# A change to a kernel

A Trainium2 kernel in Tile. Each change is traced through the code before it is run; then its result is given, and at the end why.

## The inputs

From the reference program:

~~~python
D_MODEL = 1024
BATCH = 1
SEQ = 1024
DEPTH = 1
CHUNK = 64
D_MIX = D_MODEL
D_HGRN = D_MIX // 2
D_CONV = D_MIX - D_HGRN
HGRN_HEAD_DIM = 128
HGRN_HEADS = D_HGRN // HGRN_HEAD_DIM
CONV_WIDTH = 3
CONV_GROUPS = 8
EPS = 1e-6
IN_COLS = 4 * D_HGRN + 4 * D_CONV
kernel_name = "hgrn2_shortconv_parallel_hybrid"
_drawn_inputs = setup_inputs
def setup_inputs(seed: int = 0) -> dict:
    key = jax.random.key(seed)
    ks = jax.random.split(key, 9)
    f32 = jnp.float32
    x = jax.random.normal(ks[0], (BATCH, SEQ, D_MODEL), f32)
    norm_gain = 1.0 + 0.02 * jax.random.normal(ks[1], (DEPTH, D_MODEL), f32)
    w_in = jax.random.normal(ks[2], (DEPTH, D_MODEL, IN_COLS), f32) * D_MODEL ** -0.5
    lb_logits = 1.0 + 0.1 * jax.random.normal(ks[3], (DEPTH + 1, D_HGRN), f32)
    conv_w = jax.random.normal(ks[4], (DEPTH, CONV_WIDTH, D_CONV), f32) * CONV_WIDTH ** -0.5
    hgrn_norm_gain = 1.0 + 0.02 * jax.random.normal(ks[5], (DEPTH, D_HGRN), f32)
    conv_norm_gain = 1.0 + 0.02 * jax.random.normal(ks[6], (DEPTH, D_CONV), f32)
    w_out = jax.random.normal(ks[7], (DEPTH, D_MIX, D_MODEL), f32) * D_MIX ** -0.5
    final_norm_gain = 1.0 + 0.02 * jax.random.normal(ks[8], (D_MODEL,), f32)
    return {"x": x, "norm_gain": norm_gain, "w_in": w_in, "lb_logits": lb_logits,
            "conv_w": conv_w, "hgrn_norm_gain": hgrn_norm_gain,
            "conv_norm_gain": conv_norm_gain, "w_out": w_out,
            "final_norm_gain": final_norm_gain}
def setup_inputs(seed=0):
    import zlib
    import numpy as np
    out = dict(_drawn_inputs(seed))
    spreads = {}
    factors = {}
    for name, (base, spread) in spreads.items():
        noise = np.random.default_rng([zlib.crc32(name.encode()), seed]).standard_normal(out[name].shape)
        drawn = base * np.exp(spread * noise) if base else spread * noise
        out[name] = __import__('jax').numpy.asarray(drawn.astype(out[name].dtype))
    for name, factor in factors.items():
        out[name] = (out[name] * factor).astype(out[name].dtype)
    return out
~~~

## The kernel

This version passes the check below.

~~~python
import heapq
from contextlib import ExitStack
import concourse.bass as bass
import concourse.tile as tile
from concourse import mybir
from concourse.masks import make_identity
from concourse._compat import with_exitstack
F32 = mybir.dt.float32
F32R = mybir.dt.float32r
I32 = mybir.dt.int32
AF = mybir.ActivationFunctionType
ALU = mybir.AluOpType
PSUM = bass.MemoryType.PSUM
P = 128
D = 1024
S = 1024
NK = D // P
NT = S // P
W = 512
NH = 4
CH = 64
EPS = 1e-6
NWARM = 8
STEP = 18
NLAG = 40
AHEAD = 200
TLAG = 6
C_NG, C_HLB, C_CW, C_CG, C_HG = 0, 8, 16, 28, 32
NCOL = 36
A11, A12, A22, S1, S2, S3, S4 = range(7)
OPERAND = {"M1": (A11, "B11"), "M2": (A12, "B21"), "M3": (S4, "B22"), "M4": (A22, "T4"), "M5": (S1, "T1"),
           "M6": (S2, "T2"), "M7": (S3, "T3")}
ORDER = ["M1", "M5", "M2", "M6", "M3", "M4", "M7"]
ORDER0 = ["M1", "M2", "M5", "M4", "M6", "M3", "M7"]
class Stream:
    def __init__(self, nc):
        self.T, self.n, self.heap, self.seq = nc.tensor, 0, [], 0
    def mm(self, *args, **kw):
        self.T.matmul(*args, **kw)
        self.n += 1
        if self.heap and self.heap[0][0] <= self.n:
            heapq.heappop(self.heap)[2]()
    def later(self, delay, fn):
        heapq.heappush(self.heap, (self.n + delay, self.seq, fn))
        self.seq += 1
    def flush(self):
        while self.heap:
            heapq.heappop(self.heap)[2]()
@with_exitstack
def hybrid_block(ctx: ExitStack, tc: tile.TileContext, xT, x, wv, wpair, wout, cols, fgain, out):
    nc = tc.nc
    A, V, G, T = nc.scalar, nc.vector, nc.gpsimd, nc.tensor
    const = ctx.enter_context(tc.tile_pool(name="const", bufs=1))
    hip = ctx.enter_context(tc.tile_pool(name="hip", bufs=5))
    lop = ctx.enter_context(tc.tile_pool(name="lop", bufs=5))
    rawp = ctx.enter_context(tc.tile_pool(name="rawp", bufs=4))
    tpool = ctx.enter_context(tc.tile_pool(name="tpool", bufs=3))
    tmp = ctx.enter_context(tc.tile_pool(name="tmp", bufs=8))
    qk = ctx.enter_context(tc.tile_pool(name="qk", bufs=2))
    sm = ctx.enter_context(tc.tile_pool(name="sm", bufs=2))
    dram = ctx.enter_context(tc.tile_pool(name="dram", bufs=2, space=bass.MemoryType.DRAM))
    psa = ctx.enter_context(tc.tile_pool(name="psa", bufs=1, space=PSUM))
    psb = ctx.enter_context(tc.tile_pool(name="psb", bufs=4, space=PSUM))
    ctx.enter_context(tc.manual_schedule(engines={mybir.EngineType.PE, mybir.EngineType.SP}))
    pe = Stream(nc)
    BUFS = {"tmp": 8, "keep": 4, "cn": 3}
    def t512(name, tag="tmp"):
        return tmp.tile([P, W], F32, tag=tag, name=name, bufs=BUFS[tag])
    def bank_a(i, name):
        return psa.tile([P, W], F32, tag=f"ps{i}", name=name)
    def f32(ap):
        return ap.bitcast(F32)
    XH = const.tile([P, 7, 4, W], F32R, name="XH")
    XL = const.tile([P, 7, 4, W], F32R, name="XL")
    rst = const.tile([P, NT], F32, name="rst")
    vo = const.tile([P, NT, W], F32, name="vo")
    mb = const.tile([P, 4, S], F32, name="mb")
    col = const.tile([P, NCOL], F32, name="col")
    epsc = const.tile([P, 1], F32, name="epsc")
    ones = const.tile([P, 1], F32, name="ones")
    zeros = const.tile([P, 1], F32, name="zeros")
    ident = const.tile([P, P], F32, name="ident")
    pa = [bank_a(t, f"pv{t}") for t in range(4)]
    V.memset(zeros, 0.0)
    V.memset(epsc, EPS)
    V.memset(ones, 1.0)
    for _ in range(NWARM):
        T.matmul(pa[3][:, :P], zeros.to_broadcast([P, P]), zeros.to_broadcast([P, P]), start=True, stop=True)
    make_identity(nc, ident)
    x0 = {}
    def x_at(hf, k):
        return x0[k] if hf == 0 else mb[:, k % 4, (k // 4) * W:(k // 4 + 1) * W]
    def v_parts(hf, k):
        b = ((S2, S1), (S3, S4))[hf][k // 4]
        return XH[:, b, k % 4, :], XL[:, b, k % 4, :]
    wvs = {}
    def split(hi, lo, src, eng=V):
        A.copy(hi, src)
        eng.tensor_tensor(lo, src, f32(hi), op=ALU.subtract)
    def load_wv(k):
        if k < 4:
            hi, lo = XH[:, A22, k, :], XL[:, A22, k, :]
        else:
            hi = hip.tile([P, W], F32R, tag="hi", name=f"wvh{k}")
            lo = lop.tile([P, W], F32R, tag="lo", name=f"wvl{k}")
        raw = rawp.tile([P, W], F32, tag="raw", name=f"wv{k}")
        nc.sync.dma_start(raw, wv[k])
        split(hi, lo, raw)
        wvs[k] = hi, lo
    sqacc = []
    V_ORDER = [range(NK), [4, 5, 6, 7, 0, 1, 2, 3]]
    def load_x(hf, k):
        if hf == 0:
            x0[k] = t512(f"x0_{k}")
        at = x_at(hf, k)
        hi, lo = v_parts(hf, k)
        g = col[:, C_NG + k:C_NG + k + 1]
        nc.sync.dma_start(at, xT[k, :, hf * W:(hf + 1) * W])
        if hf == 0 and k == 0:
            nc.sync.dma_start(col, cols)
        A.activation(hi, at, AF.Copy, scale=g)
        V.scalar_tensor_tensor(lo, at, g, f32(hi), op0=ALU.mult, op1=ALU.subtract)
        if hf == 1:
            i = V_ORDER[1].index(k)
            sq = t512(f"sx{k}", "cn" if i < 3 else "keep") if i < 7 else qk.tile([P, W], F32, tag="kh", name="sx")
            with tc.high_priority(AHEAD):
                A.activation(sq, at, AF.Square)
                if i == 0:
                    sqacc.append(sq)
                else:
                    G.tensor_tensor(sqacc[0], sqacc[0], sq, op=ALU.add)
    ssx = const.tile([P, 4], F32, name="ssx")
    def row_sum(t):
        xr = vo[:, 2 * t:2 * t + 2, :]
        nc.sync.dma_start(xr, x[t * P:(t + 1) * P, :].rearrange("p (a c) -> p a c", c=W))
        A.activation(xr, xr, AF.Square, accum_out=ssx[:, t:t + 1])
    def stats(hf):
        src = ssx
        if hf == 1:
            src = psb.tile([P, 4], F32, tag="ps", name="pst")
            for t in range(4):
                T.matmul(src[:, t:t + 1], sqacc[0][:, t * P:(t + 1) * P], ones, start=True, stop=True)
        r = rst[:, 4 * hf:4 * hf + 4]
        with tc.high_priority(AHEAD):
            A.activation(r, src, AF.Sqrt, bias=epsc, scale=1.0 / D)
            V.reciprocal(r, r)
    def normalise(hf):
        pr = psb.tile([P, W], F32, tag="ps", name=f"pr{hf}")
        for t in range(4):
            T.transpose(pr[:, t * P:(t + 1) * P], rst[:, 4 * hf + t:4 * hf + t + 1].to_broadcast([P, P]), ident)
        for k in (0, 4, 1, 5, 2, 6, 3, 7):
            at = x_at(hf, k)
            with tc.high_priority(AHEAD):
                V.scalar_tensor_tensor(at, at, col[:, C_NG + k:C_NG + k + 1], pr, op0=ALU.mult, op1=ALU.mult)
    def split_a(b, eng, ks=range(4)):
        for k in ks:
            at = x_at(*{A11: (0, k), A12: (0, k + 4), A22: (1, k + 4)}[b])
            split(XH[:, b, k, :], XL[:, b, k, :], at, eng)
    SUMS = {S3: ((0, 0), (0, 0), (1, 0), ALU.subtract), S1: ((1, 0), (1, 0), (1, 4), ALU.add),
            S2: ((1, 4), (1, 4), (0, 0), ALU.subtract), S4: ((0, 4), (0, 4), (1, 4), ALU.subtract)}
    def x_sum(which, k, eng):
        (h0, k0), (h1, k1), (h2, k2), op = SUMS[which]
        eng.tensor_tensor(x_at(h0, k + k0), x_at(h1, k + k1), x_at(h2, k + k2), op=op)
    def split_sum(which, k):
        h0, k0 = SUMS[which][0]
        split(XH[:, which, k, :], XL[:, which, k, :], x_at(h0, k + k0))
    def v_mms(hf, tiles, k):
        xh, xl = v_parts(hf, k)
        wh, wl = wvs[k]
        for t, p_ in enumerate(tiles):
            c = slice(t * P, (t + 1) * P)
            pe.mm(p_, xh[:, c], wh, start=(k == V_ORDER[hf][0]), stop=False)
            pe.mm(p_, xh[:, c], wl, start=False, stop=False)
            pe.mm(p_, xl[:, c], wh, start=False, stop=(k == V_ORDER[hf][-1]))
    def v_out(hf, tiles):
        for t, p_ in enumerate(tiles):
            with tc.high_priority(AHEAD):
                A.activation(vo[:, 4 * hf + t, :], p_, AF.Copy, scale=rst[:, 4 * hf + t:4 * hf + t + 1])
    pe.later(7 * 12 + 6, lambda: normalise(0))
    for k in range(NK):
        load_wv(k)
        load_x(0, k)
        if 2 <= k < 6:
            row_sum(k - 2)
        if k == NK - 1:
            stats(0)
        v_mms(0, pa, k)
    for k in V_ORDER[1]:
        load_x(1, k)
    pe.later(34, lambda: stats(1))
    pe.later(47, lambda: normalise(1))
    pb = [psb.tile([P, W], F32, tag="ps", name=f"pv{t}") for t in range(4, 7)]
    mask = const.tile([P, P], F32, name="mask")
    G.memset(mask, 1.0)
    G.affine_select(out=mask, in_=mask, pattern=[[1, P]], compare_op=ALU.is_ge, fill=0.0, base=0,
                    channel_multiplier=-1)
    bones = const.tile([P, 2], F32, name="bones")
    G.memset(bones, 0.0)
    G.memset(bones[0:64, 0:1], 1.0 / 64)
    G.memset(bones[64:128, 1:2], 1.0 / 64)
    NS = 3
    scbuf = [const.tile([P, P], F32, name=f"sc{i}") for i in range(NS)]
    for s_ in scbuf:
        G.memset(s_, 0.0)
    lbt = const.tile([P, 4, NH], F32, name="lbt")
    l0, l1 = col[:, C_HLB:C_HLB + NH], col[:, C_HLB + NH:C_HLB + 2 * NH]
    V.tensor_tensor(lbt[:, 0], l0, l1, op=ALU.max)
    V.tensor_tensor(lbt[:, 1], l0, lbt[:, 0], op=ALU.subtract)
    V.tensor_tensor(lbt[:, 2], l1, lbt[:, 0], op=ALU.subtract)
    ex = const.tile([P, 2, NH], F32, name="ex")
    A.activation(ex, lbt[:, 1:3], AF.Exp)
    V.tensor_tensor(lbt[:, 3], ex[:, 0], ex[:, 1], op=ALU.add)
    V.reciprocal(lbt[:, 3], lbt[:, 3])
    lb = const.tile([P, NH], F32, name="lb")
    V.tensor_tensor(lb, ex[:, 0], lbt[:, 3], op=ALU.mult)
    oml = const.tile([P, NH], F32, name="oml")
    V.tensor_scalar(oml, lb, -1.0, 1.0, op0=ALU.mult, op1=ALU.add)
    noml = const.tile([P, NH], F32, name="noml")
    V.tensor_scalar(noml, oml, -1.0, None, op0=ALU.mult)
    npair = wpair.shape[0]
    wops = {}
    def prep(n):
        b = {}
        for name, i in (("b11", 0), ("b12", 1), ("b21", 3), ("b22", 2)):
            b[name] = rawp.tile([P, W], F32, tag="raw", name=f"{name}_{n}")
            nc.sync.dma_start(b[name], wpair[n, i])
        ops = {}
        def part(name, src):
            hi = hip.tile([P, W], F32R, tag="hi", name=f"h{name}_{n}")
            lo = lop.tile([P, W], F32R, tag="lo", name=f"l{name}_{n}")
            split(hi, lo, src)
            ops[name] = hi, lo
        def diff(name, a, b_, eng):
            t = tpool.tile([P, W], F32, tag="t", name=f"{name}_{n}")
            eng.tensor_tensor(t, a, b_, op=ALU.subtract)
            return t
        t = {}
        def operand(name):
            if name not in t:
                t[name] = {
                    "T1": lambda: diff("t1", b["b12"], b["b11"], G),
                    "T2": lambda: diff("t2", b["b22"], operand("T1"), V),
                    "T3": lambda: diff("t3", b["b22"], b["b12"], V),
                    "T4": lambda: diff("t4", b["b21"], operand("T2"), G),
                }.get(name, lambda: b[name.lower()])()
            return t[name]
        for step in ORDER0 if n == 0 else ORDER:
            part(OPERAND[step][1], operand(OPERAND[step][1]))
        wops[n] = ops
    def product(ps, a, w, first):
        wh_, wl_ = w
        more = {} if first else {"skip_group_check": True}
        for k in range(4):
            c = slice(k * P, (k + 1) * P)
            pe.mm(ps, wh_[:, c], XH[:, a, k, :], start=(first and k == 0), stop=False, **more)
            pe.mm(ps, wh_[:, c], XL[:, a, k, :], start=False, stop=False, **more)
            pe.mm(ps, wl_[:, c], XH[:, a, k, :], start=False, stop=(k == 3), **more)
    free = [1, 2, 3, 0]
    def pair(n, c11, c12, c22, c21, mid=None):
        ops = wops.pop(n)
        ib, id_, ia, ie = free
        free[:] = [ia, id_, ie, ib]
        def keep(name, ps):
            t = t512(f"{name}_{n}", "keep")
            with tc.high_priority(AHEAD):
                A.copy(t, ps)
            return t
        banks = {key: bank_a(i, f"p{key}_{n}") for key, i in (("b", ib), ("d", id_), ("a", ia), ("e", ie))}
        kept = {}
        for i, step in enumerate(ORDER0 if n == 0 else ORDER):
            key, first, name = {"M1": ("b", True, "m1"), "M2": ("a", True, None), "M3": ("d", False, None),
                                "M4": ("e", True, "m4"), "M5": ("d", True, "m5"), "M6": ("b", False, "u2"),
                                "M7": ("b", False, None)}[step]
            ps = banks[key]
            product(ps, OPERAND[step][0], ops[OPERAND[step][1]], first)
            if name is not None:
                kept[name] = keep(name, ps)
            if step == "M2":
                c11(ps, kept["m1"])
            elif step == "M3":
                c12(ps, kept["u2"])
            elif step == "M7":
                c22(ps, kept["m5"])
                c21(ps, kept["m4"])
            if i == 2 and n + 1 < npair:
                prep(n + 1)
            if step == "M6" and mid is not None:
                mid()
    def add(out_, ps, t):
        V.tensor_tensor(out_, ps, t, op=ALU.add)
    def head(h, n):
        gates = [None, None]
        gts = sm.tile([P, NT, 2], F32, tag="gt", name=f"gt{h}")
        qhs = [qk.tile([P, W], F32, tag="qh", name=f"qh{h}_{hf}") for hf in range(2)]
        lbc, omc, nomc = lb[:, h:h + 1], oml[:, h:h + 1], noml[:, h:h + 1]
        def forget(hf):
            def on(ps, t):
                nm = f"{h}_{hf}"
                s_ = t512(f"f{nm}")
                add(s_, ps, t)
                A.activation(s_, s_, AF.Sigmoid)
                kh = qk.tile([P, W], F32, tag="kh", name=f"kh{nm}")
                A.activation(kh, s_, AF.Identity, scale=nomc, bias=omc)
                A.activation(s_, s_, AF.Identity, scale=omc, bias=lbc)
                e = t512(f"e{nm}")
                for c0 in range(0, W, CH):
                    V.tensor_tensor_scan(e[:, c0:c0 + CH], s_[:, c0:c0 + CH], zeros.to_broadcast([P, CH]), 1.0, op0=ALU.mult,
                                         op1=ALU.add)
                ei = t512(f"ei{nm}")
                for c0 in range(0, W, W // 4):
                    V.reciprocal(ei[:, c0:c0 + W // 4], e[:, c0:c0 + W // 4])
                ev = e.rearrange("p (a b c) -> p a b c", b=2, c=CH)
                eiv = ei.rearrange("p (a b c) -> p a b c", b=2, c=CH)
                gt = gts[:, 4 * hf:4 * hf + 4]
                A.copy(gt, ev[:, :, :, CH - 1])
                G.tensor_tensor(kh, kh, ei, op=ALU.mult)
                khv = kh.rearrange("p (a b c) -> p a b c", b=2, c=CH)
                G.tensor_tensor(khv[:, :, 0, :], khv[:, :, 0, :], gt[:, :, 0:1].to_broadcast([P, 4, CH]), op=ALU.mult)
                G.tensor_tensor(ev[:, :, 0, :], ev[:, :, 0, :], eiv[:, :, 0, CH - 1:CH].to_broadcast([P, 4, CH]),
                                op=ALU.mult)
                gates[hf] = kh, e
            return on
        def query(hf):
            def on(ps, t):
                add(qhs[hf], ps, t)
            return on
        pair(n, forget(0), query(0), query(1), forget(1))
        for hf in range(2):
            V.tensor_tensor(qhs[hf], qhs[hf], gates[hf][1], op=ALU.mult)
        gg = sm.tile([P, NT - 1], F32, tag="gg", name=f"gg{h}")
        V.tensor_tensor(gg, gts[:, 0:NT - 1, 1], gts[:, 1:NT, 0], op=ALU.mult)
        kts, states, decayed = {}, {}, {}
        def scores(pr):
            hf, a = divmod(pr, 4)
            n_ = f"{h}_{pr}"
            kp, qp = gates[hf][0][:, a * P:(a + 1) * P], qhs[hf][:, a * P:(a + 1) * P]
            psc = psb.tile([P, 2, P], F32, tag="ps", name=f"psc{n_}")
            T.matmul(psc[:, 0], kp, qp, start=True, stop=True)
            T.transpose(psc[:, 1], kp, ident)
            kts[pr] = sm.tile([P, P], F32, tag="kt", name=f"kt{n_}", bufs=3)
            with tc.high_priority(AHEAD):
                A.copy(kts[pr], psc[:, 1])
                V.copy_predicated(scbuf[(h * NT + pr) % NS], mask.bitcast(I32), psc[:, 0])
        def combine(pr):
            hf, a = divmod(pr, 4)
            n_ = f"{h}_{pr}"
            qp = qhs[hf][:, a * P:(a + 1) * P]
            vp = vo[:, pr, h * P:(h + 1) * P]
            sc, state = scbuf[(h * NT + pr) % NS], states.get(pr)
            po = psb.tile([P, 2, P], F32, tag="ps", name=f"po{n_}")
            if pr < NT - 1:
                T.matmul(po[:, 1], kts[pr], vp, start=True, stop=True)
            if state is not None:
                T.matmul(po[:, 0], qp, state, start=True, stop=False)
            T.matmul(po[:, 0], sc, vp, start=(state is None), stop=True)
            if pr < NT - 1:
                st = sm.tile([P, P], F32, tag="state", name=f"st{n_}")
                g = gg[:, pr:pr + 1]
                with tc.high_priority(AHEAD):
                    if state is None:
                        V.tensor_scalar(st, po[:, 1], g, None, op0=ALU.mult)
                    else:
                        V.scalar_tensor_tensor(st, po[:, 1], g, decayed[pr], op0=ALU.mult, op1=ALU.add)
                states[pr + 1] = st
                if pr < NT - 2:
                    decayed[pr + 1] = sm.tile([P, P], F32, tag="dec", name=f"dec{n_}")
                    A.activation(decayed[pr + 1], st, AF.Copy, scale=gg[:, pr + 1:pr + 2])
            A.copy(vp, po[:, 0])
            sq = sm.tile([P, P], F32, tag="sq", name=f"sq{n_}", bufs=1)
            A.activation(sq, po[:, 0], AF.Square, accum_out=ssa[:, h, pr:pr + 1])
            if pr < NT - 1:
                pe.later(STEP if pr else STEP + 8, lambda: combine(pr + 1))
                if pr < NT - 2:
                    pe.later(1, lambda: scores(pr + 2))
            else:
                head_norm(h)
        pe.later(20, lambda: scores(0))
        pe.later(30, lambda: scores(1))
        pe.later(50, lambda: combine(0))
    ssa = const.tile([P, NH, NT], F32, name="ssa")
    def head_norm(h):
        s = ssa[:, h, :]
        A.activation(s, s, AF.Sqrt, bias=epsc, scale=1.0 / P)
        V.reciprocal(s, s)
        for hf in range(2):
            ov = vo[:, 4 * hf:4 * hf + 4, h * P:(h + 1) * P]
            G.tensor_tensor(ov, ov, s[:, 4 * hf:4 * hf + 4].unsqueeze(2).to_broadcast([P, 4, P]), op=ALU.mult)
    def conv_y(j, hf):
        return mb[:, j, hf * W:(hf + 1) * W]
    def conv_in(j, n):
        cw = [col[:, C_CW + 3 * j + i:C_CW + 3 * j + i + 1] for i in range(3)]
        us = [t512(f"us{j}_{hf}") for hf in range(2)]
        def conv(hf):
            y, cu = conv_y(j, hf), us[hf]
            A.activation(y, cu, AF.Copy, scale=cw[2])
            for i in (1, 2):
                V.scalar_tensor_tensor(y[:, i:], cu[:, :W - i], cw[2 - i], y[:, i:], op0=ALU.mult, op1=ALU.add)
                if hf == 1:
                    V.scalar_tensor_tensor(y[:, :i], us[0][:, W - i:], cw[2 - i], y[:, :i], op0=ALU.mult, op1=ALU.add)
        c1 = t512(f"c{j}_1")
        def on_c0(ps, t):
            c0 = t512(f"c{j}_0")
            add(c0, ps, t)
            V.tensor_tensor(us[0], us[0], c0, op=ALU.mult)
            conv(0)
        def on_u1(ps, t):
            add(us[1], ps, t)
            V.tensor_tensor(us[1], us[1], c1, op=ALU.mult)
        pair(n, lambda ps, t: add(us[0], ps, t), on_c0, lambda ps, t: add(c1, ps, t), on_u1)
        conv(1)
    def conv_out(j, n):
        cg = col[:, C_CG + j:C_CG + j + 1]
        def norm(hf, sq):
            pss = psb.tile([P, 2, 4], F32, tag="ps", name=f"pss{j}_{hf}")
            for t in range(4):
                T.matmul(pss[:, :, t], sq[:, t * P:(t + 1) * P], bones, start=True, stop=True)
            r2 = sm.tile([P, 2, 4], F32, tag="r2", name=f"r2{j}_{hf}")
            A.activation(r2, pss, AF.Sqrt, bias=epsc, scale=1.0)
            V.reciprocal(r2, r2)
            rows = dram.tile([2, 4, P], F32, tag="rows", name=f"rows{j}_{hf}")
            nc.sync.dma_start(rows.rearrange("g t p -> p (g t)"), r2.rearrange("p g t -> p (g t)"))
            rs2 = t512(f"rs2{j}_{hf}", "cn")
            for g in range(2):
                nc.sync.dma_start(rs2[g * 64:(g + 1) * 64, :],
                                  rows[g].rearrange("t p -> (t p)").partition_broadcast(64))
            y = conv_y(j, hf)
            V.scalar_tensor_tensor(y, y, cg, rs2, op0=ALU.mult, op1=ALU.mult)
        def on_b(hf):
            def on(ps, t):
                nm = f"{j}_{hf}"
                y = conv_y(j, hf)
                b = t512(f"b{nm}", "cn")
                add(b, ps, t)
                V.tensor_tensor(y, y, b, op=ALU.mult)
                A.activation(b, y, AF.Square)
                pe.later(NLAG, lambda: norm(hf, b))
            return on
        def on_z(hf):
            def on(ps, t):
                nm = f"{j}_{hf}"
                y = conv_y(j, hf)
                z = t512(f"z{nm}")
                add(z, ps, t)
                sg = t512(f"sg{nm}")
                A.activation(sg, z, AF.Sigmoid)
                G.tensor_tensor(z, z, sg, op=ALU.mult)
                zs[hf] = z
                if hf == 0:
                    G.tensor_tensor(y, y, z, op=ALU.mult)
            return on
        zs = [None, None]
        def on_b1(ps, t):
            on_b(1)(ps, t)
            y = conv_y(j, 1)
            G.tensor_tensor(y, y, zs[1], op=ALU.mult)
        pair(n, on_b(0), on_z(0), on_z(1), on_b1)
    place = {4: (A11, 0), 5: (A11, 2), 6: (A12, 0), 7: (A12, 2), 0: (S2, 0), 1: (S2, 2), 2: (S1, 0), 3: (S1, 2)}
    def mixed(part, k, hf):
        b, u = place[k]
        return part[:, b, u + hf, :]
    def conv_split():
        for k in range(4, 8):
            for hf in range(2):
                hi = mixed(XH, k, hf)
                A.copy(hi, conv_y(k - 4, hf))
                V.tensor_tensor(mixed(XL, k, hf), conv_y(k - 4, hf), f32(hi), op=ALU.subtract)
    def gate_a(i, n, mid=None):
        todo = []
        def on(j, hf):
            def on_(ps, t):
                z = t512(f"za{j}_{hf}")
                sg = qk.tile([P, W], F32, tag="kh", name=f"sga{j}_{hf}")
                add(z, ps, t)
                A.activation(sg, z, AF.Sigmoid)
                G.tensor_tensor(z, z, sg, op=ALU.mult)
                def channels():
                    pt = psb.tile([P, W], F32, tag="ps", name=f"pt{j}_{hf}")
                    for t_ in range(4):
                        T.transpose(pt[:, t_ * P:(t_ + 1) * P], vo[:, 4 * hf + t_, j * P:(j + 1) * P], ident)
                    V.scalar_tensor_tensor(z, pt, col[:, C_HG + j:C_HG + j + 1], z, op0=ALU.mult, op1=ALU.mult)
                    todo.append((j, hf, z))
                pe.later(1, channels)
            return on_
        pair(n, on(2 * i, 0), on(2 * i + 1, 0), on(2 * i + 1, 1), on(2 * i, 1), mid)
        return todo
    def a_split(todo):
        for j, hf, z in todo:
            hi = mixed(XH, j, hf)
            A.copy(hi, z)
            V.tensor_tensor(mixed(XL, j, hf), z, f32(hi), op=ALU.subtract)
    p7 = bank_a(0, "pv7")
    v_out(0, pa)
    tiles = pb + [p7]
    for i, k in enumerate(V_ORDER[1]):
        v_mms(1, tiles, k)
        if i == 0:
            prep(0)
            split_a(A11, V)
        if i == 2:
            split_a(A12, G)
        if i == 3:
            for k_ in range(4):
                x_sum(S3, k_, V)
                x_sum(S1, k_, V)
                split_sum(S1, k_)
        if i >= 4:
            split_a(A22, G, [k])
    v_out(1, tiles)
    for k in range(4):
        x_sum(S2, k, V)
        split_sum(S2, k)
        x_sum(S4, k, G)
        split_sum(S4, k)
    for k in range(4):
        split_sum(S3, k)
    wo = {}
    OUT_ORDER = [4, 5, 6, 7, 0, 1, 2, 3]
    def load_out(n, k):
        i = OUT_ORDER.index(k)
        if n == 1:
            hi, lo = [part[:, (S3, A22)[i // 4], i % 4, :] for part in (XH, XL)]
        elif i >= 5:
            hi, lo = [part[:, S4, i - 5, :] for part in (XH, XL)]
        else:
            hi = hip.tile([P, W], F32R, tag="hi", name=f"woh{k}")
            lo = lop.tile([P, W], F32R, tag="lo", name=f"wol{k}")
        raw = rawp.tile([P, W], F32, tag="raw", name=f"wo{n}_{k}")
        nc.sync.dma_start(raw, wout[n, k])
        split(hi, lo, raw)
        wo[n, k] = hi, lo
    for h in range(NH):
        head(h, 3 * h)
        conv_in(h, 3 * h + 1)
        conv_out(h, 3 * h + 2)
    first = gate_a(0, 12)
    def mid():
        conv_split()
        a_split(first)
        for k in OUT_ORDER[:5]:
            load_out(0, k)
    second = gate_a(1, 13, mid)
    for k in OUT_ORDER[5:]:
        load_out(0, k)
    ssr = const.tile([P, 2, NT], F32, name="ssr")
    rf = const.tile([P, NT], F32, name="rf")
    groups = [[0, 1]] + [[t] for t in range(2, NT)]
    jobs = [(0, g) for g in groups] + [(1, [t]) for t in range(NT)]
    xres, r0, r1 = {}, {}, {}
    ssl = const.tile([P, 1], F32, name="ssl")
    def out_mms(ps, slots, n, ks, c0=0, c1=W):
        for k in ks:
            hi, lo = wo[n, k]
            wh, wl = hi[:, c0:c1], lo[:, c0:c1]
            for p_, t in zip(ps, slots):
                p_ = p_[:, c0:c1]
                c = slice(t % 4 * P, (t % 4 + 1) * P)
                xh, xl = mixed(XH, k, t // 4)[:, c], mixed(XL, k, t // 4)[:, c]
                pe.mm(p_, xh, wh, start=(k == OUT_ORDER[0]), stop=False)
                pe.mm(p_, xh, wl, start=False, stop=False)
                pe.mm(p_, xl, wh, start=False, stop=(k == OUT_ORDER[-1]))
    def residual(i):
        if i < len(jobs):
            n, g = jobs[i]
            for t in g:
                xres[n, t] = t512(f"xo{n}_{t}")
                nc.sync.dma_start(xres[n, t], x[t * P:(t + 1) * P, n * W:(n + 1) * W])
    residual(0)
    residual(1)
    gf = [tpool.tile([P, W], F32, tag="t", name=f"gf{n}") for n in range(2)]
    for n in range(2):
        nc.sync.dma_start(gf[n], fgain[n * W:(n + 1) * W].partition_broadcast(P))
    for i, (n, g) in enumerate(jobs):
        last = i == len(jobs) - 1
        for c0, c1 in [(0, W // 2), (W // 2, W)] if last else [(0, W)]:
            ps = []
            for t in g:
                ps.append(bank_a(free[0], f"po{n}_{t}_{c0}"))
                free.append(free.pop(0))
            if i == 0:
                out_mms(ps, g, n, OUT_ORDER[:6])
                pe.flush()
                a_split(second)
                for k in range(NK):
                    load_out(1, OUT_ORDER[k])
                out_mms(ps, g, n, OUT_ORDER[6:])
            else:
                out_mms(ps, g, n, OUT_ORDER, c0, c1)
            for t, po in zip(g, ps):
                xr = xres[n, t]
                if c0 == 0:
                    if n == 0:
                        r0[t] = vo[:, t, :]
                    else:
                        r1[t] = t512(f"r1_{t}")
                r = (r0 if n == 0 else r1)[t][:, c0:c1]
                V.tensor_tensor(r, po[:, c0:c1], xr[:, c0:c1], op=ALU.add)
                A.activation(xr[:, c0:c1], r, AF.Square, accum_out=ssr[:, n, t:t + 1] if c0 == 0 else ssl)
                if n == 0:
                    G.tensor_tensor(r, r, gf[0], op=ALU.mult)
                elif last:
                    V.tensor_tensor(r, r, gf[1][:, c0:c1], op=ALU.mult)
        residual(i + 2)
        if n == 0:
            continue
        t = g[0]
        rc, ot = rf[:, t:t + 1], out[t * P:(t + 1) * P, :]
        y0, y1 = t512(f"y0_{t}", "keep"), t512(f"y1_{t}", "keep")
        V.tensor_tensor(rc, ssr[:, 0, t:t + 1], ssr[:, 1, t:t + 1], op=ALU.add)
        if last:
            V.tensor_scalar(rc, rc, 1.0 / D, EPS, op0=ALU.mult, op1=ALU.add)
            A.activation(rc, ssl, AF.Sqrt, bias=rc, scale=1.0 / D)
            V.reciprocal(rc, rc)
            V.tensor_scalar(y0, r0[t], rc, None, op0=ALU.mult)
            nc.sync.dma_start(ot[:, :W], y0)
            A.activation(y1[:, :W // 2], r1[t][:, :W // 2], AF.Copy, scale=rc)
            V.tensor_scalar(y1[:, W // 2:], r1[t][:, W // 2:], rc, None, op0=ALU.mult)
            nc.sync.dma_start(ot[:, W:], y1)
        else:
            A.activation(rc, rc, AF.Sqrt, bias=epsc, scale=1.0 / D)
            V.reciprocal(rc, rc)
            V.scalar_tensor_tensor(y1, r1[t], rc, gf[1], op0=ALU.mult, op1=ALU.mult)
            A.activation(y0, r0[t], AF.Copy, scale=rc)
            nc.sync.dma_start(ot[:, :W], y0)
            nc.sync.dma_start(ot[:, W:], y1)
    pe.flush()
_OUT_SHAPE = (1, S, D)
def _pack(inputs):
    import numpy as np
    x = np.asarray(inputs["x"])[0]
    w = np.asarray(inputs["w_in"])[0]
    wo = np.asarray(inputs["w_out"])[0]
    def blocks(c0, c1):
        def one(half, c):
            return w[half * W:(half + 1) * W, c:c + P].reshape(4, P, P).transpose(1, 0, 2).reshape(P, W)
        return np.stack([one(0, c0), one(0, c1), one(1, c1), one(1, c0)])
    pairs = []
    for h in range(NH):
        pairs.append((W + h * P, h * P))
        pairs.append((4 * W + h * P, 6 * W + h * P))
        pairs.append((5 * W + h * P, 7 * W + h * P))
    pairs += [(3 * W, 3 * W + P), (3 * W + 2 * P, 3 * W + 3 * P)]
    lb = np.asarray(inputs["lb_logits"]).reshape(2, NH, P).transpose(2, 0, 1).reshape(P, 2 * NH)
    cw = np.asarray(inputs["conv_w"])[0].reshape(3, 4, P).transpose(2, 1, 0).reshape(P, 12)
    ng = np.asarray(inputs["norm_gain"])[0].reshape(NK, P).T
    cg = np.asarray(inputs["conv_norm_gain"])[0].reshape(4, P).T
    hg = np.asarray(inputs["hgrn_norm_gain"])[0].reshape(4, P).T
    c = np.ascontiguousarray
    return {
        "xT": c(x.T.reshape(NK, P, S)),
        "x": c(x),
        "wv": c(w[:, 2 * W:3 * W].reshape(NK, P, W)),
        "wpair": c(np.stack([blocks(*p) for p in pairs])),
        "wout": c(np.stack([wo[:, :W].reshape(NK, P, W), wo[:, W:].reshape(NK, P, W)])),
        "cols": c(np.concatenate([ng, lb, cw, cg, hg], axis=1)),
        "fgain": c(np.asarray(inputs["final_norm_gain"])),
    }
def kernel(**inputs):
    import concourse.bacc as bacc
    from concourse.bass_utils import run_bass_kernel_spmd
    arrays = _pack(inputs)
    nc = bacc.Bacc("TRN2", target_bir_lowering=False, num_devices=1, dynamic_dma_scratch_size=256)
    args = [nc.dram_tensor(k, a.shape, mybir.dt.from_np(a.dtype), kind="ExternalInput").ap()
            for k, a in arrays.items()]
    out = nc.dram_tensor("out", (S, D), F32, kind="ExternalOutput").ap()
    with tile.TileContext(nc, schedule_with_timeline_sim=True) as tc:
        hybrid_block(tc, *args, out)
    r = run_bass_kernel_spmd(nc, [arrays], core_ids=[0])
    return r.results[0]["out"].reshape(_OUT_SHAPE)
~~~

## The check

Each version is built for the chip and then run in the instruction-level simulator with its race detector on. The run must end, and the outputs must be finite and agree with the reference within bounds. A version can fail by a data race, a semaphore race, a deadlock, NaN or inf, wrong values, a read of memory that it has not written, or a refusal by the build. The simulator fills memory that was never written with NaN and refuses most reads of bytes that still belong to an earlier tile. Tile gives a tile its slot at its first write; tiles of one tag take their slots in the order in which the code first writes them, while other ready work may be reordered; a deadlock over slots is found when the kernel is built. The race detector takes semaphore waits and drains, with what follows from them, as order. Queue order serves between TensorE's matmuls and transposes, except in the row-tile case below; on another engine it does not order a compute instruction's write after an earlier compute instruction's read, whatever the distance. It also counts as data races, when nothing orders them, two engines on one PSUM bank and 32-partition quadrant, reads included; two matmuls from different row tiles of one tiling mode into one bank and quadrant; and two Pool instructions in which different Q7 cores both read or both write the same 16 partitions, the cores being counted from each operand's start partition. A wait on an engine's compute instruction covers its earlier compute instructions. Most reads of SBUF or PSUM bytes last written under another tensor's name are refused, padding included.

## Change 1, to the kernel above

~~~diff
--- before.py
+++ after.py
@@ -22,7 +22,7 @@
 EPS = 1e-6
 NWARM = 8
 STEP = 18
-NLAG = 40
+NLAG = 30
 AHEAD = 200
 TLAG = 6
 C_NG, C_HLB, C_CW, C_CG, C_HG = 0, 8, 16, 28, 32
@@ -51,16 +51,16 @@
     nc = tc.nc
     A, V, G, T = nc.scalar, nc.vector, nc.gpsimd, nc.tensor
     const = ctx.enter_context(tc.tile_pool(name="const", bufs=1))
-    hip = ctx.enter_context(tc.tile_pool(name="hip", bufs=5))
-    lop = ctx.enter_context(tc.tile_pool(name="lop", bufs=5))
+    hip = ctx.enter_context(tc.tile_pool(name="hip", bufs=6))
+    lop = ctx.enter_context(tc.tile_pool(name="lop", bufs=6))
     rawp = ctx.enter_context(tc.tile_pool(name="rawp", bufs=4))
-    tpool = ctx.enter_context(tc.tile_pool(name="tpool", bufs=3))
     tmp = ctx.enter_context(tc.tile_pool(name="tmp", bufs=8))
     qk = ctx.enter_context(tc.tile_pool(name="qk", bufs=2))
     sm = ctx.enter_context(tc.tile_pool(name="sm", bufs=2))
     dram = ctx.enter_context(tc.tile_pool(name="dram", bufs=2, space=bass.MemoryType.DRAM))
     psa = ctx.enter_context(tc.tile_pool(name="psa", bufs=1, space=PSUM))
-    psb = ctx.enter_context(tc.tile_pool(name="psb", bufs=4, space=PSUM))
+    psb = ctx.enter_context(tc.tile_pool(name="psb", bufs=2, space=PSUM))
+    pst = ctx.enter_context(tc.tile_pool(name="pst", bufs=2, space=PSUM))
     ctx.enter_context(tc.manual_schedule(engines={mybir.EngineType.PE, mybir.EngineType.SP}))
     pe = Stream(nc)
     BUFS = {"tmp": 8, "keep": 4, "cn": 3}
@@ -107,7 +107,6 @@
         nc.sync.dma_start(raw, wv[k])
         split(hi, lo, raw)
         wvs[k] = hi, lo
-    sqacc = []
     V_ORDER = [range(NK), [4, 5, 6, 7, 0, 1, 2, 3]]
     def load_x(hf, k):
         if hf == 0:
@@ -120,32 +119,26 @@
             nc.sync.dma_start(col, cols)
         A.activation(hi, at, AF.Copy, scale=g)
         V.scalar_tensor_tensor(lo, at, g, f32(hi), op0=ALU.mult, op1=ALU.subtract)
-        if hf == 1:
-            i = V_ORDER[1].index(k)
-            sq = t512(f"sx{k}", "cn" if i < 3 else "keep") if i < 7 else qk.tile([P, W], F32, tag="kh", name="sx")
-            with tc.high_priority(AHEAD):
-                A.activation(sq, at, AF.Square)
-                if i == 0:
-                    sqacc.append(sq)
-                else:
-                    G.tensor_tensor(sqacc[0], sqacc[0], sq, op=ALU.add)
-    ssx = const.tile([P, 4], F32, name="ssx")
+    ssx = const.tile([P, 2, 4], F32, name="ssx")
+    ssy = const.tile([P, 4], F32, name="ssy")
     def row_sum(t):
         xr = vo[:, 2 * t:2 * t + 2, :]
         nc.sync.dma_start(xr, x[t * P:(t + 1) * P, :].rearrange("p (a c) -> p a c", c=W))
-        A.activation(xr, xr, AF.Square, accum_out=ssx[:, t:t + 1])
+        A.activation(xr, xr, AF.Square, accum_out=ssx[:, 0, t:t + 1])
+    def half_row_sum(i):
+        t, a = divmod(i, 2)
+        xr = t512(f"xr{i}", "keep" if i < 4 else "cn") if i < 7 else qk.tile([P, W], F32, tag="kh", name="xr7")
+        nc.sync.dma_start(xr, x[(4 + t) * P:(5 + t) * P, a * W:(a + 1) * W])
+        A.activation(xr, xr, AF.Square, accum_out=(ssy if a else ssx[:, 1])[:, t:t + 1])
     def stats(hf):
-        src = ssx
-        if hf == 1:
-            src = psb.tile([P, 4], F32, tag="ps", name="pst")
-            for t in range(4):
-                T.matmul(src[:, t:t + 1], sqacc[0][:, t * P:(t + 1) * P], ones, start=True, stop=True)
         r = rst[:, 4 * hf:4 * hf + 4]
         with tc.high_priority(AHEAD):
-            A.activation(r, src, AF.Sqrt, bias=epsc, scale=1.0 / D)
+            if hf == 1:
+                V.tensor_tensor(ssx[:, 1], ssx[:, 1], ssy, op=ALU.add)
+            A.activation(r, ssx[:, hf], AF.Sqrt, bias=epsc, scale=1.0 / D)
             V.reciprocal(r, r)
     def normalise(hf):
-        pr = psb.tile([P, W], F32, tag="ps", name=f"pr{hf}")
+        pr = pst.tile([P, W], F32, tag="t", name=f"pr{hf}")
         for t in range(4):
             T.transpose(pr[:, t * P:(t + 1) * P], rst[:, 4 * hf + t:4 * hf + t + 1].to_broadcast([P, P]), ident)
         for k in (0, 4, 1, 5, 2, 6, 3, 7):
@@ -185,11 +178,14 @@
         if k == NK - 1:
             stats(0)
         v_mms(0, pa, k)
-    for k in V_ORDER[1]:
+    for i, k in enumerate(V_ORDER[1]):
         load_x(1, k)
-    pe.later(34, lambda: stats(1))
-    pe.later(47, lambda: normalise(1))
-    pb = [psb.tile([P, W], F32, tag="ps", name=f"pv{t}") for t in range(4, 7)]
+        if 1 <= i < 5:
+            half_row_sum(2 * i - 2)
+            half_row_sum(2 * i - 1)
+    stats(1)
+    pe.later(24, lambda: normalise(1))
+    pb = [psb.tile([P, W], F32, tag="ps", name=f"pv{t}") for t in range(4, 6)]
     mask = const.tile([P, P], F32, name="mask")
     G.memset(mask, 1.0)
     G.affine_select(out=mask, in_=mask, pattern=[[1, P]], compare_op=ALU.is_ge, fill=0.0, base=0,
@@ -230,18 +226,18 @@
             lo = lop.tile([P, W], F32R, tag="lo", name=f"l{name}_{n}")
             split(hi, lo, src)
             ops[name] = hi, lo
-        def diff(name, a, b_, eng):
-            t = tpool.tile([P, W], F32, tag="t", name=f"{name}_{n}")
-            eng.tensor_tensor(t, a, b_, op=ALU.subtract)
+        def diff(name, a, b_):
+            t = pst.tile([P, W], F32, tag="t", name=f"{name}_{n}")
+            V.tensor_tensor(t, a, b_, op=ALU.subtract)
             return t
         t = {}
         def operand(name):
             if name not in t:
                 t[name] = {
-                    "T1": lambda: diff("t1", b["b12"], b["b11"], G),
-                    "T2": lambda: diff("t2", b["b22"], operand("T1"), V),
-                    "T3": lambda: diff("t3", b["b22"], b["b12"], V),
-                    "T4": lambda: diff("t4", b["b21"], operand("T2"), G),
+                    "T1": lambda: diff("t1", b["b12"], b["b11"]),
+                    "T2": lambda: diff("t2", b["b22"], operand("T1")),
+                    "T3": lambda: diff("t3", b["b22"], b["b12"]),
+                    "T4": lambda: diff("t4", b["b21"], operand("T2")),
                 }.get(name, lambda: b[name.lower()])()
             return t[name]
         for step in ORDER0 if n == 0 else ORDER:
@@ -255,7 +251,7 @@
             pe.mm(ps, wh_[:, c], XH[:, a, k, :], start=(first and k == 0), stop=False, **more)
             pe.mm(ps, wh_[:, c], XL[:, a, k, :], start=False, stop=False, **more)
             pe.mm(ps, wl_[:, c], XH[:, a, k, :], start=False, stop=(k == 3), **more)
-    free = [1, 2, 3, 0]
+    free = [2, 0, 3, 1]
     def pair(n, c11, c12, c22, c21, mid=None):
         ops = wops.pop(n)
         ib, id_, ia, ie = free
@@ -411,20 +407,33 @@
     def conv_out(j, n):
         cg = col[:, C_CG + j:C_CG + j + 1]
         def norm(hf, sq):
-            pss = psb.tile([P, 2, 4], F32, tag="ps", name=f"pss{j}_{hf}")
+            nm = f"{j}_{hf}"
+            pss = psb.tile([P, 2, 4], F32, tag="ps", name=f"pss{nm}")
             for t in range(4):
                 T.matmul(pss[:, :, t], sq[:, t * P:(t + 1) * P], bones, start=True, stop=True)
-            r2 = sm.tile([P, 2, 4], F32, tag="r2", name=f"r2{j}_{hf}")
+            r2 = sm.tile([P, 2, 4], F32, tag="r2", name=f"r2{nm}")
             A.activation(r2, pss, AF.Sqrt, bias=epsc, scale=1.0)
             V.reciprocal(r2, r2)
-            rows = dram.tile([2, 4, P], F32, tag="rows", name=f"rows{j}_{hf}")
-            nc.sync.dma_start(rows.rearrange("g t p -> p (g t)"), r2.rearrange("p g t -> p (g t)"))
-            rs2 = t512(f"rs2{j}_{hf}", "cn")
-            for g in range(2):
-                nc.sync.dma_start(rs2[g * 64:(g + 1) * 64, :],
-                                  rows[g].rearrange("t p -> (t p)").partition_broadcast(64))
-            y = conv_y(j, hf)
-            V.scalar_tensor_tensor(y, y, cg, rs2, op0=ALU.mult, op1=ALU.mult)
+            def to_rows():
+                prr = psb.tile([2 * 4, P], F32, tag="ps", name=f"prr{nm}")
+                T.transpose(prr, r2.rearrange("p g t -> p (g t)"), ident)
+                rr = sm.tile([2 * 4, P], F32, tag="rr", name=f"rr{nm}", bufs=1)
+                A.copy(rr, prr)
+                pe.later(8, lambda: store(rr))
+            def store(rr):
+                rows = dram.tile([2 * 4, P], F32, tag="rows", name=f"rows{nm}")
+                nc.sync.dma_start(rows, rr)
+                pe.later(16, lambda: load(rows))
+            def load(rows):
+                rs2 = t512(f"rs2{nm}", "cn")
+                for g in range(2):
+                    nc.sync.dma_start(rs2[g * 64:(g + 1) * 64, :],
+                                      rows[g * 4:(g + 1) * 4].rearrange("t p -> (t p)").partition_broadcast(64))
+                pe.later(16, lambda: scale(rs2))
+            def scale(rs2):
+                y = conv_y(j, hf)
+                V.scalar_tensor_tensor(y, y, cg, rs2, op0=ALU.mult, op1=ALU.mult)
+            pe.later(14, to_rows)
         def on_b(hf):
             def on(ps, t):
                 nm = f"{j}_{hf}"
@@ -474,7 +483,7 @@
                 A.activation(sg, z, AF.Sigmoid)
                 G.tensor_tensor(z, z, sg, op=ALU.mult)
                 def channels():
-                    pt = psb.tile([P, W], F32, tag="ps", name=f"pt{j}_{hf}")
+                    pt = pst.tile([P, W], F32, tag="t", name=f"pt{j}_{hf}")
                     for t_ in range(4):
                         T.transpose(pt[:, t_ * P:(t_ + 1) * P], vo[:, 4 * hf + t_, j * P:(j + 1) * P], ident)
                     V.scalar_tensor_tensor(z, pt, col[:, C_HG + j:C_HG + j + 1], z, op0=ALU.mult, op1=ALU.mult)
@@ -488,15 +497,14 @@
             hi = mixed(XH, j, hf)
             A.copy(hi, z)
             V.tensor_tensor(mixed(XL, j, hf), z, f32(hi), op=ALU.subtract)
-    p7 = bank_a(0, "pv7")
     v_out(0, pa)
-    tiles = pb + [p7]
+    tiles = pb + [bank_a(0, "pv6"), bank_a(1, "pv7")]
     for i, k in enumerate(V_ORDER[1]):
         v_mms(1, tiles, k)
         if i == 0:
-            prep(0)
             split_a(A11, V)
         if i == 2:
+            prep(0)
             split_a(A12, G)
         if i == 3:
             for k_ in range(4):
@@ -509,7 +517,7 @@
     for k in range(4):
         x_sum(S2, k, V)
         split_sum(S2, k)
-        x_sum(S4, k, G)
+        x_sum(S4, k, V)
         split_sum(S4, k)
     for k in range(4):
         split_sum(S3, k)
@@ -566,7 +574,7 @@
                 nc.sync.dma_start(xres[n, t], x[t * P:(t + 1) * P, n * W:(n + 1) * W])
     residual(0)
     residual(1)
-    gf = [tpool.tile([P, W], F32, tag="t", name=f"gf{n}") for n in range(2)]
+    gf = [qk.tile([P, W], F32, tag="qh", name=f"gf{n}") for n in range(2)]
     for n in range(2):
         nc.sync.dma_start(gf[n], fgain[n * W:(n + 1) * W].partition_broadcast(P))
     for i, (n, g) in enumerate(jobs):
~~~

### Trace

1. Hunks in order.
- `NLAG` goes from 40 to 30.
- `hip`/`lop` go from 5 to 6 slots, and `tpool` is removed. `psb` goes from 4 to 2, and a new PSUM pool `pst` has 2.
- The square sums of half 1 become `half_row_sum`, using tags "keep", "cn", "kh" and the new `ssy`. `stats(1)` loses its matmuls.
- `normalise` puts `pr` in `pst` tag "t". `normalise(1)` is due 24 matmuls on, and `pb` has two tiles.
- `diff` writes `pst` tag "t" on V for T1 to T4.
- `free` is reordered.
- `norm` becomes a chain `to_rows`, `store`, `load`, `scale`, with a transpose and a one-slot "rr".
- `pt` in `gate_a` moves to `pst` tag "t".
- pv6 and pv7 take banks 0 and 1. `prep(0)` moves to i == 2, S4 sums go to V, and `gf` goes to "qh".

2. Space. PSUM: `psa` has tags ps0 to ps3 (4 banks), `psb` 2 and `pst` 2, which is 8 of 8. SBUF: `tpool` gives back 6 KiB, `hip` and `lop` take 4 KiB, rr takes about 512 B. The net is a shrink, so space closes.

3. Operands. T1 to T4 now lie in PSUM. Would GpSimd touch them? `V.tensor_tensor(t, a, b_, ...)` replaces the G variants, and `split(hi, lo, src)` defaults to A and V. The Trainium skill allows at most one PSUM tensor input on VectorE: T2 reads b22 (SBUF) and T1 (PSUM), T4 reads b21 and T2, and the split reads src (PSUM) and `f32(hi)` (SBUF). Each has one. Outputs are fp32, a 4-byte dtype, as the skill asks of VectorE's PSUM writes. `normalise` and `channels` read one PSUM tensor each. Legal.

4. `half_row_sum`. Trips i = 0..3 use four "keep" slots, 4..6 three "cn" slots, and 7 one "kh" slot. Rows (4+t), halves a = 0, 1, land in `ssx[:, 1]` and `ssy`. All eight columns are written before `stats(1)` adds them, since the calls occur at list positions 1 to 4 and `stats(1)` follows the loop. The value equals the old row sum. Closed.

5. `pr1` against `prep(0)`. Half 0 emits 96 matmuls, so `normalise(1)` fires after 24 matmuls of half 1. `prep(0)` is emitted after 36. So tag "t" runs pr0, pr1, then t1_0, t2_0, t4_0, t3_0. pr1 waits only for pr0 or a free slot. Closed.

6. `prep(0)` with two "t" slots. ORDER0 gives T1 slot 0, T2 slot 1, then T4 takes slot 0 once T1's split and T2's diff are done, and T3 takes slot 1 once T2 is split and T4's diff has read it. In `hip`, wv4 to wv7 come first, and half 1 visits 4..7 first. The seventh operand waits for M1's product, and nothing on TensorE before M1 needs T3. Closed.

7. Preps 1 to 11 follow ORDER: T1, T2, T4, T3 in tag "t", with no TensorE tile in that tag between. A split that waits for `hip` waits only for products of the current pair, and those already have their operands. This closes for the pairs in which only `diff` uses the tag.

8. Now pair 12, `gate_a(0, 12)`. `on_` ends in `pe.later(1, channels)`. Step order is M1, M5, M2; at M2 the callback `c11` registers `channels` for (0, 0). The same iteration then reaches `if i == 2 and n + 1 < npair: prep(n + 1)`. `npair` is 14, so `prep(13)` is emitted next. Only after that does `product` for M6 issue its first matmul, after which the heap pops `channels`. At most a few other due items can come before it, as one pops per matmul, and 48 matmuls (M6, M3, M4, M7) remain. So the emitted tag order is t1_13, t2_13, t4_13, t3_13, pt0_0, and the transposes into pt0_0 sit in TensorE's order near the start of M6.

9. Does pt0_0 get a slot there? The two slots go T1: 0, T2: 1, T4: 0, T3: 1, pt: 0. pt0_0 therefore needs T3 to be first written and T4 or T3 released. T3 needs T2 released, which needs T2's split, `A.copy(hi, src)` into a `hip` tile.

10. Count `hip`. Pair 12's tiles are in order M1, M5, M2, M6, M3, M4, M7; call them a1..a7. Prep 13 adds b1 (B11), b2 (T1), b3 (B21), b4 (T2), b5 (B22), b6 (T4), b7 (T3). There are 6 slots. When TensorE is at the start of M6, a1, a2, a3 are released, while a4..a7 are held for M6, M3, M4, M7. That leaves 2 slots, taken by b1 and b2. b3 waits for a4, released only when M6's product is finished; b4 then waits for a5 (M3), b5 for a6 and b6 for a7 (M7). b tiles are read only in pair 13, so they free nothing. `lop` counts the same.

11. Follow the cycle. pt0_0's transposes wait for t3_13's first write and a slot. t3_13 waits for t2_13's release. That waits for the T2 split into b4, which waits for a5, freed by M3's matmuls. M3's matmuls stand behind pt0_0's transposes on TensorE. `manual_schedule(engines={PE, SP})` keeps TensorE in code order, so the transposes cannot be moved past M3.

12. Could an early pt slip ahead of T3? Tiles of one tag are first written in code order, so no. Could T2 be released without its split? `ORDER` includes M6 with `"T2"`, and `part` splits it, so no. Might `channels` fire later than M7? Its due time is one matmul after M2. The heap then holds at most the tail of head 3 and of conv chain 3, a handful of items, so no. Before the change pt came from `psb`, away from `diff`'s tag, so this edge is new.

13. Remaining places. The norm chain: b0, b1, rs2_0, rs2_1 in "cn". For hf 0, norm is at +30, `to_rows` +44, `store` +52, `load` +68 after M2, while on_b1 comes at +48, so three slots serve in order. `rows` is written by the `store` DMA and read by the `load` DMA through one tile, so Tile orders them. The transpose of r2 [128, 8] gives [8, 128], and row g*4+t matches the old layout. The last `scale` is about 84 matmuls past pair 11, before `conv_split` in pair 13. `gf` takes "qh" slots after head 3's last use. None of these fails.

14. Weighing. Values, operands and space look sound. The cycle over `pst` tag "t", `hip` slots and TensorE's fixed order in pair 12 holds on every schedule that keeps the code's tag order, and it is met when the kernel is built. The forecast is a deadlock over slots.

Verdict before the run: it deadlocks (chance of passing: 5 in 100).

### Result

The version deadlocked.

~~~text
DeadlockException: Deadlock detected!
Tile hB21_13_3417 (needed by I-3419, InstTensorCopy from kernel.py::98) is waiting for a slot of tag 'hi' of pool 'hip' (bufs=6); all of that tag's slots are held by hB11_13_3407, hB22_12_3187, hT1_13_3413, hT2_12_3183, hT3_12_3199, hT4_12_3193.
If the tiles on a line above must be live at the same time, raise bufs= for their tag or give some of them another tag.
  line 673, in kernel: with tile.TileContext(nc, schedule_with_timeline_sim=True) as tc:
~~~

## Trying a fix

Steps 8 to 11 found this. hB11_13_3407 and hT1_13_3413 are b1 and b2; the four pair-12 holders feed M6, M3, M4 and M7; hB21_13_3417 is b3, behind all 6 slots. Moving `pt` off tag "t" removes TensorE's wait on prep 13.

~~~diff
--- before.py
+++ after.py
@@ -484,5 +484,5 @@
                 G.tensor_tensor(z, z, sg, op=ALU.mult)
                 def channels():
-                    pt = pst.tile([P, W], F32, tag="t", name=f"pt{j}_{hf}")
+                    pt = psb.tile([P, W], F32, tag="ps", name=f"pt{j}_{hf}")
                     for t_ in range(4):
                         T.transpose(pt[:, t_ * P:(t_ + 1) * P], vo[:, 4 * hf + t_, j * P:(j + 1) * P], ident)
~~~

In `psb`, `pt` follows only the last head's `po` and the conv chain's `pss` and `prr`, whose readers need no later product. M6 can then run and free the slot for hB21_13. PSUM stays at 8 banks, and `pst` serves only `pr` and `diff`. The new risk is two `psb` slots shared by scores, norms and transposes, or a fault that the build deadlock hid. No cycle is seen there, so passing is likely. Chance of passing: 86 in 100.

The patched version passed the check.

The run confirms that moving `pt` to `psb` lets the build finish and the check pass; the patched version was not run on a chip. The patch cures the cycle and keeps the rest of the change. It gives up the separation of `pt` from the norm tiles in a two-slot tag. The forecast's list of what `pt` follows in `psb` is too narrow: before the `po`, `pss` and `prr` tiles that it names, tag "ps" also held `psc` tiles and the two `pb` tiles. The printed code shows no other place to mend.

## Why change 1 failed

Two rules decide the case. By the stated rules of Tile, tiles of one tag are first written in code order, so a `pt` in tag "t" comes behind every `diff` tile that `prep(13)` emits. By the kernel's `manual_schedule`, TensorE keeps code order, so the rest of M6 stays behind the transposes.

Before the change, `pt` lay in `psb` and the differences lay in the SBUF pool `tpool`, so no transpose waited for operand preparation. The message names only the `hip` end of the cycle; the passing run, with nothing changed but the pool and tag of `pt`, bears out the other end.

On a chip. The build stops while the instructions are being ordered, so no program exists and nothing reaches a chip.

The trace in hindsight. Steps 8 to 11 decided it, and the message agrees with the count in step 10. Step 11 follows the cycle through "a5, freed by M3's matmuls"; the printed stall is one tile earlier, at b3, which needs M6's end, so the loop already closes there.

Step 12's "a handful of items" was an uncounted estimate; the T2 operand of pair 12 still being held shows that M6 had not finished. The patched version settles the doubts about space, operands and the norm chain for the simulator. Step 7 is wrong about the seventh operand: with six `hip` slots, the split of T3 waits for the next pair's M1 to release B11, not for a product of the current pair; M1 already has its operand, so no cycle follows. Step 6 is loose about T3's slot: `ORDER0` splits T4 before T2, so T3 may take T4's slot instead. Neither touches the verdict.

To carry over. When a delayed TensorE tile is moved into a small pool tag that operand preparation also uses, list the tag's first writes in emitted order and check whether an earlier tile in it is freed only through slots held for matmuls that come after the delayed one on TensorE.
